# A change to a kernel

A Trainium2 kernel in raw Bass. Each change is traced through the code before it is run; then its result is given, and at the end why.

## The inputs

From the reference program:

~~~python
D_MODEL = 1024
BATCH = 1
SEQ = 256
DEPTH = 2
MIX_WIDTH = D_MODEL
RWKV_WIDTH = MIX_WIDTH // 2
HEAD_SIZE = 64
RWKV_HEADS = RWKV_WIDTH // HEAD_SIZE
DECAY_LORA = 64
AAA_LORA = 64
MV_LORA = 32
GATE_LORA = 128
RWKV_COLS = 3 * RWKV_WIDTH + DECAY_LORA + AAA_LORA + GATE_LORA
POOL_WIDTH = MIX_WIDTH - RWKV_WIDTH
POOL_WINDOWS = (2, 4, 8, 16)
POOL_GROUP = POOL_WIDTH // len(POOL_WINDOWS)
IN_COLS = RWKV_COLS + POOL_WIDTH
GN_EPS = 64e-5
NORM_EPS = 1e-6
N_KEYS = 128
N_EXPERTS = N_KEYS * N_KEYS
PEER_HEADS = 8
PEER_QDIM = 256
PEER_HALF = PEER_QDIM // 2
PEER_TOPK = 16
TOK_BLOCK = 128
N_A_LAYERS = DEPTH // 2
N_B_LAYERS = DEPTH - N_A_LAYERS
D_RNN = D_MODEL
LRU_HEADS = 4
LRU_BLOCK = D_RNN // LRU_HEADS
CONV_WIDTH = 4
LRU_C = 8.0
MLA_HEADS = 16
QK_NOPE = 64
QK_ROPE = 32
V_HEAD = 64
Q_LORA = 384
KV_LORA = 256
ROPE_THETA = 10000.0
Q_BLOCK = 128
ATTN_SCALE = 1.0 / math.sqrt(QK_NOPE + QK_ROPE)
N_EXPERTS_2 = N_KEYS * N_KEYS
PEER_HALF_2 = PEER_QDIM // 2
def setup_inputs(seed=0):
    out = dict(first_inputs(seed))
    for name, value in second_inputs(seed + 1).items():
        if name != "x":
            out[name + "_2"] = value
    return out
def setup_inputs(seed=0):
    import zlib
    import numpy as np
    out = dict(_drawn_inputs(seed))
    spreads = {}
    factors = {'ln1_g': 4.77,
     'w_up': 5.05,
     'a0': 3.014,
     'a_up': 3.254,
     'vres_down': 5.455,
     'vres_mu': 6.845,
     'vres_v0': 5.183,
     'vres_up': 5.301,
     'k_k': 43.416,
     'k_a': 4.692,
     'r_k': 3.383,
     'lnx_g': 23.485,
     'lnx_b': 21.514,
     'pool_scale': 5.471,
     'ln2_g': 3.833,
     'lnf_g': 3.636,
     'norm_mix_g_2': 2.712,
     'norm_ffn_g_2': 3.09,
     'lru_ba_2': 8.0,
     'lru_bx_2': 5.598,
     'kv_ada_b_2': 5.929,
     'kv_norm_g_2': 8.0,
     'mla_kv_latent_g_2': 7.328,
     'mla_q_latent_g_2': 8.0,
     'final_g_2': 7.761}
    for name, (base, spread) in spreads.items():
        noise = np.random.default_rng([zlib.crc32(name.encode()), seed]).standard_normal(out[name].shape)
        drawn = base * np.exp(spread * noise) if base else spread * noise
        out[name] = __import__('jax').numpy.asarray(drawn.astype(out[name].dtype))
    for name, factor in factors.items():
        out[name] = (out[name] * factor).astype(out[name].dtype)
    return out
~~~

## The kernel

This version passes the check below. Parts that the changes do not touch are left out, as marked.

~~~python
from contextlib import ExitStack, contextmanager
import numpy as np
import concourse.bass as bass
from concourse import mybir
F32 = mybir.dt.float32
F32R = mybir.dt.float32r
U32 = mybir.dt.uint32
I32 = mybir.dt.int32
ALU = mybir.AluOpType
ACT = mybir.ActivationFunctionType
AX = mybir.AxisListType
P = 128
T = 256
D = 1024
DC = D // P
# ... lines 16 to 39 left out
for _l in range(4):
    _cols(f"ada_b{_l}", 48)
    _cols(f"mix_g{_l}", 8)
    _cols(f"ffn_g{_l}", 8)
# ... lines 44 to 50 left out
for _n in ("conv_b", "ba", "bx", "lam", "kv_g", "final_g"):
# ... lines 52 to 58 left out
SEGS = {}
FIRST = 16
ADA = {}
def _plan():
    n = w = 0
    for l in range(4):
        mix = [[("in0", 18), ("out0", 8)], [("in1", 19), ("out1", 8)],
               [("lgate", 8), ("lrec", 8), ("lout", 8)],
               [("dkv", 4), ("dq", 3), ("wo", 8)]][l]
# ... lines 68 to 70 left out
        for name, count in mix + [(f"q{l}", 16)]:
            SEGS[name] = (n, count, "w", w)
            n, w = n + count, w + count
        SEGS[f"u{l}"] = (n, KEYS, "u", l)
# ... lines 75 to 78 left out
        SEGS[f"v{l}"] = (n, KEYS, "v", l)
# ... lines 80 to 84 left out
for _name in SEGS:
    TAKEN[_name] = _e
    if _name[0] != "v":
        _e += SEGS[_name][1]
# ... lines 89 to 94 left out
SMALL = {"mix0": 64, "mix1": 128, "mix2": 144, "mix3": 224}
# ... lines 96 to 110 left out
def in_loops(eng, name, a, b, body):
    tiles_in_loops(eng, SEGS[name][0] + a, b - a, lambda n, j, k, i: body(n, j, k + a, i))
def tiles_in_loops(eng, first, count, body):
    k = 0
    while k < count and first + k < RAW:
        body(first + k, first + k, k, None)
        k += 1
    turns = (count - k) // 4
    if turns >= 2:
        with eng.Fori(0, turns) as i:
            for j in range(4):
                body(first + k + j + i * 4, first + k + j, k + j + i * 4, i)
        k += 4 * turns
    while k < count:
        body(first + k, first + k, k, None)
        k += 1
class Seen:
    def __init__(self, eng, chain):
        self.eng, self.chain_sem, self.base, self.here = eng, chain, {}, None
    def __call__(self, sem, k=1):
        if self.here is None:
            self.base[sem.name] = self.base.get(sem.name, 0) + k
            self.eng.wait_ge(sem, self.base[sem.name])
        else:
# ... lines 135 to 137 left out
            self.eng.wait_ge(sem, at if i is None else i * per[sem.name] + at)
    def skip(self, sem, k):
        if self.here is None:
# ... lines 141 to 158 left out
def build(nc, x_in_dram, w_tiles, u_tiles, v_tiles, params, consts, lora, lru_w, mla_w, mla_uv, keys_t, pool_inv,
          positions, out):
    with ExitStack() as ctx:
# ... lines 162 to 174 left out
        mods = sb("mods", [P, 48])
        mod_kv = sb("mod_kv", [P, 16])
# ... lines 177 to 184 left out
        def pcol(name):
            a, n = PCOLS[name]
            return par[:, a:a + n]
# ... lines 188 to 201 left out
        def act_slot(k, i):
            if i is None:
# ... lines 204 to 216 left out
        wide = carve([("w", (DC, T))])["w"]
# ... lines 218 to 360 left out
        def _(sp):
# ... lines 362 to 368 left out
            for name, (first, count, source, s0) in SEGS.items():
                def load(n, j, k, i, name=name, source=source, s0=s0):
                    if i is None and n < RAW:
# ... lines 372 to 382 left out
                if name == "in0":
                    for k in range(count):
# ... lines 385 to 390 left out
                for k in range(min(RAW, count)):
                    load(first + k, first + k, k, None)
                if count > RAW:
                    in_loops(sp, name, RAW, count, load)
            for c in range(DC):
                sp.wait_ge(fin, c + 1)
                sp.dma_start(out[:, c, :], wide[:, c, :]).then_inc(out_done, 16)
            sp.wait_ge(out_done, 16 * DC)
        @block.gpsimd
        def _(pool):
            seen = Seen(pool, chains["pool"])
            def pooling(l):
                pool.wait_ge(small_in, SMALL[f"mix{l}"])
# ... lines 404 to 438 left out
            def fetch_late(l):
                first, count = ADA[l]
                pool.wait_ge(gated, T // 4 * l)
                for t in range(count):
# ... lines 443 to 445 left out
            for l in range(4):
# ... lines 447 to 461 left out
                    a = ml_at("uq")
                    pool.dma_start(arena[:, a:a + 64 * P].rearrange("p (m k) -> p m k", k=P), mla_w).then_inc(small_in, 16)
                    pool.dma_start(ml["uv"], mla_uv).then_inc(small_in, 16)
                    pool.dma_start(ml["posi"].bitcast(I32), positions[0:1, :].broadcast_to([P, T])).then_inc(small_in, 16)
                    for tt in range(TT):
                        pool.dma_start(ml["posqi"][:, tt:tt + 1].bitcast(I32),
                                       positions[0:1, tt * P:(tt + 1) * P].rearrange("a p -> p a")).then_inc(small_in, 16)
                pool.wait_ge(h_split, DC * HSPLIT[f"ffn{l}"])
                pool.dma_start(tk["keys"], keys_t[l]).then_inc(keys_in, 16)
                if l < 3:
                    fetch_late(l + 1)
        @block.scalar
        def _(act):
            seen = Seen(act, chains["act"])
            def upper(n, j, i, name):
                turn = (j // RAW + 1 + FIRST // RAW) if i is None else i + (j // RAW + 1 + FIRST // RAW)
                act.wait_ge(loaded[j % RAW], turn * 16)
# ... lines 479 to 490 stand in the diff
                tiles_in_loops(act, first + 2, count - 2, step)
                for k in (count - 2, count - 1):
                    act.wait_ge(tile_used, first + k + 1)
                    take_out(k, (first + k) % 2).then_inc(taken, 1)
            def at(k):
                return bass.ds(k, 1) if not isinstance(k, int) else slice(k, k + 1)
            def norm():
                seen(ms_ready)
                act.activation(rinv_all, ms_all, ACT.Sqrt).then_inc(root, 1)
            def modulate(shift):
                for c in range(DC):
                    seen(normed)
                    act.activation(h_hi[:, c, :], wide[:, c, :], ACT.Identity, bias=shift[:, c:c + 1]).then_inc(h_up, 1)
            def split_upper(ready):
                for c in range(DC):
                    seen(ready)
                    act.copy(h_hi[:, c, :], wide[:, c, :]).then_inc(h_up, 1)
            def rwkv(l):
                rw = rk["rw"]
                project(f"in{l}", lambda k, b: act.copy(rk["z"][:, at(k), 1:], ps[:, b:b + 1, 0:T]))
                seen(shifted)
                act.activation(rw[0:64, 12, :], rw[0:64, 12, :], ACT.Tanh).then_inc(lora_in, 1)
                act.activation(rw[:, 13, :], rw[:, 13, :], ACT.Sigmoid).then_inc(lora_in, 1)
                seen(lora_mm)
                for g in range(G4):
                    lo, hi = ps[:, 2 + g // 2, (g % 2) * T:(g % 2 + 1) * T], ps[:, 4 + g // 2, (g % 2) * T:(g % 2 + 1) * T]
                    d = act.activation(rk["dec"][:, g, :], lo, ACT.Sigmoid, bias=pcol(f"w0{l}")[:, g:g + 1])
                    act.activation(rk["a"][:, g, :], hi, ACT.Sigmoid, bias=pcol(f"a0{l}")[:, g:g + 1])
                for g in range(G4):
                    ins = act.copy(rk["gate"][:, g, :], ps[:, 6 + g // 2, (g % 2) * T:(g % 2 + 1) * T])
                if l:
                    for g in range(G4):
                        ins = act.activation(rk["tmp"][:, g, :], ps[:, g // 2, (g % 2) * T:(g % 2 + 1) * T], ACT.Sigmoid,
                                             bias=pcol("vres_v0")[:, g:g + 1])
                seen.link(ins)
                act.activation(rk["dec"], rk["dec"], ACT.Exp, scale=-DECAY).then_inc(lora_out, 1)
                seen(hsum)
# ... lines 528 to 533 stand in the diff
                split_upper(mix_ready)
            def chunks(l):
                def out_of(name, k):
                    act.wait_ge(pe_blk, l * PAIR_STEPS + NTH[name, k] + 1)
                    act.copy(pair_at[k][name], pair_bank(NTH[name, k] % 8)).then_inc(blk_copied, 1)
                for name in ("At", "Bt", "Kt", "Vt", "Gm", "XA", "U0"):
                    out_of(name, 0)
# ... lines 541 to 550 stand in the diff
                    act.activation(lr["rg"][:, c, :], ps[:, bank, half], ACT.Sigmoid, bias=pcol("ba")[:, c:c + 1])
                    ins = act.activation(lr["ig"][:, c, :], ps[:, 4 + bank, half], ACT.Sigmoid,
                                         bias=pcol("bx")[:, c:c + 1])
                ins.then_inc(gates_out, 1)
                seen(la_ready)
                act.activation(lr["tau"], lr["la"], ACT.Tanh, scale=-1.0).then_inc(ea_ready, 1)
                act.activation(lr["a"], lr["la"], ACT.Exp).then_inc(ea_ready, 1)
                seen(beta_in)
                act.activation(lr["tau"], lr["tau"], ACT.Sqrt, scale=2.0).then_inc(beta, 1)
                split_upper(mix_ready)
# ... lines 561 to 567 stand in the diff
                act.activation(ml["sin"], ml["sin"], ACT.Sin).then_inc(trig, 1)
# ... lines 569 to 574 stand in the diff
                        seen(pt_mm)
                    s, p, st = (ml[n][:, h % 2] for n in ("s", "p", "st"))
                    for q in range(TT):
                        ins = act.activation(p[:, q, :], s[:, q, :], ACT.Exp, bias=st[:, q:q + 1],
# ... lines 579 to 587 stand in the diff
                    a = 0 if which.startswith("mix") else 24
                    modulate(mods[:, a:a + 8])
            def odd_hots(l):
                away = acc[:, :].rearrange("p (b q k) -> p b q k", b=2, q=4)
                n = T // 8
                def distances(m):
                    if m >= 2:
                        act.wait_ge(weighted, n * l + m - 1)
                    for q in range(4):
                        t = 8 * m + 4 + q
                        ins = act.activation(away[:, m % 2, q, :], iota, ACT.Abs, bias=sel[:, 1, t:t + 1], scale=-1.0)
                    ins.then_inc(away_done, 1)
                def weights(m):
                    act.wait_ge(away_done, n * l + m + 1)
                    if m:
                        act.wait_ge(gates_t, T // 4 * l + 2 * m)
                    for q in range(4):
                        t = 8 * m + 4 + q
                        ins = act.activation(oh2[:, 1, q, :], away[:, m % 2, q, :], ACT.Relu, bias=sel[:, 2, t:t + 1],
                                             scale=minus_w[:, 4 * m + q:4 * m + q + 1])
# ... lines 608 to 613 left out
            def peer(l):
# ... lines 615 to 621 left out
                first = SEGS[name][0]
                def gelu(k, i, b):
                    act.activation(act_slot(k, i), by_quads(ps[:, b, 0:T]), ACT.Gelu).then_inc(taken, 1)
                def step(n, j, k, i):
                    upper(n, j, i, name)
                    gelu(j - first - 2, i, j % 2)
                upper(first, first, None, name)
                upper(first + 1, first + 1, None, name)
# ... lines 630 to 640 left out
                in_loops(act, name, TK_SLOT + 2, KEYS, step)
                for k in (KEYS - 2, KEYS - 1):
                    act.wait_ge(tile_used, first + k + 1)
                    gelu(k, None, (first + k) % 2)
                odd_hots(l)
                name = f"v{l}"
                first = SEGS[name][0]
                act.wait_ge(gated, (T // 4) * (l + 1))
                def upper_gated(k, i, j):
                    act.copy(by_quads(wa_hi[:, j % 4, :]), act_slot(k, i)).then_inc(wah, 1)
                def step(n, j, k, i):
                    upper(n, j, i, name)
                    upper_gated(j - first + 1, i, j + 1)
                upper_gated(0, None, first)
                tiles_in_loops(act, first, KEYS - 1, step)
                upper(first + KEYS - 1, first + KEYS - 1, None, name)
            act.wait_ge(par_in, 32)
            act.activation(c_act[:, 0, :], pcol("c0"), ACT.Silu).then_inc(c_ready, 1)
# ... lines 659 to 674 stand in the diff
        @block.vector
        def _(dve):
            seen = Seen(dve, chains["dve"])
            link = seen.link
            tts, ts, stt, cp = dve.tensor_tensor, dve.tensor_scalar, dve.scalar_tensor_tensor, dve.tensor_copy
            def lower(n, j, name):
# ... lines 681 to 694 stand in the diff
                    lower(first + k, first + k, name)
                    take_out(k - 2, (first + k) % 2).then_inc(taken, 1)
                for k in (count - 2, count - 1):
                    dve.wait_ge(tile_used, first + k + 1)
                    take_out(k, (first + k) % 2).then_inc(taken, 1)
                dve.wait_ge(taken, TAKEN[name] + count)
            def add_bias(l, groups, bank):
                bias = pcol(f"ada_b{l}")
                a, b = 8 * groups[0], 8 * groups[-1] + 8
                if a == 48:
                    return tts(mod_kv[:, :], ps[:, bank, a:b], pcol("kv_ada_b"), ALU.add)
                return tts(mods[:, a:b], ps[:, bank, a:b], bias[:, a:b], ALU.add)
            def first_modulation(l):
                dve.wait_ge(row_turned, TURNED[l - 1] + 2)
                link(add_bias(l, FIRST_GROUPS[l], 5))
            def second_modulation(l):
                dve.wait_ge(row_turned, TURNED[l])
                add_bias(l, SECOND_GROUPS[l], 3).then_inc(mod_ready, 1)
            def fold_first(a, b):
                for k in range(a, b):
                    dve.wait_ge(loaded[k % RAW], 16 * (k // RAW + 1))
                    g, kc = divmod(k, 8)
                    into, c = first_accs[g], c_act[:, 0, kc:kc + 1]
                    if kc == 0:
                        link(ts(into, raw[:, k % RAW, :], c, None, ALU.mult), folded)
                    else:
                        link(stt(into, raw[:, k % RAW, :], c, into, ALU.mult, ALU.add), folded)
            def first_norm():
                dve.wait_ge(x_in, 16)
                square()
                dve.wait_ge(c_ready, 2)
                fold_first(0, 4)
                mean_square()
                fold_first(4, 7)
                inverse_root()
                fold_first(7, FIRST)
# ... lines 731 to 736 stand in the diff
                add_bias(0, SECOND_GROUPS[0], 0)
            def fold_mid(t):
                dve.wait_ge(mid_in[t % 4], 16 * (t // 4 + 1))
                g, kc = divmod(t, 8)
                into, c = first_accs[2 + g], c_act[:, 0, kc:kc + 1]
                if kc == 0:
                    link(ts(into, dve_bufs[t % 4], c, None, ALU.mult), mid_folded)
                else:
                    link(stt(into, dve_bufs[t % 4], c, into, ALU.mult, ALU.add), mid_folded)
            def fold_late(l, g, kc, i):
                at = 64 * (g if i is None else i) + 16 * (kc // 2 + 1) + (0 if i is None else 64 * g)
                dve.wait_ge(ada_in[kc % 2], FOLDS_BEFORE[l] * 8 + at)
                into = late_acc(g if i is None else i + g)
                c, buf = c_act[:, l // 2, kc:kc + 1], fold_bufs[kc % 2]
                if kc == 0:
                    ins = ts(into, buf, c, None, ALU.mult)
                else:
                    ins = stt(into, buf, c, into, ALU.mult, ALU.add)
# ... lines 755 to 762 stand in the diff
                for c in range(0, DC, 2):
                    tts(wide[:, c:c + 2, :], x[:, c:c + 2, :], x[:, c:c + 2, :], ALU.mult).then_inc(squares, 1)
            def mean_square():
                seen(sumsq)
                ts(ms_all, ps[:, 2, 0:T], 1.0 / D, EPS, ALU.mult, ALU.add).then_inc(ms_ready, 1)
            def inverse_root():
                seen(root)
                link(dve.reciprocal(rinv_all, rinv_all))
            def scaled_by(to, g, c, done):
                stt(to[:, c, :], x[:, c, :], g[:, c:c + 1], rinv_all, ALU.mult, ALU.mult).then_inc(done, 1)
            def modulated(shift):
                def lower_of(c):
                    seen(h_up)
                    stt(h_lo[:, c, :], wide[:, c, :], shift[:, c:c + 1], h_hi[:, c, :].bitcast(F32), ALU.add, ALU.subtract)\
                        .then_inc(h_split, 1)
                for c in range(DC):
                    scaled_by(wide, gain, c, normed)
                    if c >= 2:
# ... lines 781 to 789 stand in the diff
                for c in range(DC):
                    seen(h_up)
                    tts(h_lo[:, c, :], wide[:, c, :], h_hi[:, c, :].bitcast(F32), ALU.subtract).then_inc(h_split, 1)
            def rwkv(l):
                z, rw, kk, kp, a, v = rk["z"], rk["rw"], rk["kk"], rk["kp"], rk["a"], rk["rw"][:, 8:12, :]
                r, k, tmp, tmp2 = rw[:, 0:4, :], rw[:, 4:8, :], rk["tmp"], rk["d1"]
                name = f"in{l}"
                first, count = SEGS[name][:2]
# ... lines 798 to 804 stand in the diff
                    lowers(name)
                dve.wait_ge(taken, TAKEN[name] + count)
                link(tts(rw[:, 0:14, :], z[:, 0:14, 0:T], z[:, 0:14, 1:T + 1], ALU.subtract), z_free)
                if l:
                    link(tts(rw[:, 14, :], z[:, 18, 0:T], z[:, 18, 1:T + 1], ALU.subtract))
                for m in range(14 + l):
                    ins = stt(rw[:, m, :], rw[:, m, :], pcol(f"mu{l}")[:, m:m + 1], z[:, m + 4 * (m == 14), 1:],
                              ALU.mult, ALU.add)
                link(ins, shifted)
                if not l:
                    cp(v_first[:, :, :], v)
                for g in range(G4):
                    ins = ts(kk[:, g, :], k[:, g, :], pcol(f"k_k{l}")[:, g:g + 1], None, ALU.mult)
                link(ins)
                seen(lora_out)
                if l:
                    link(tts(v_first[:, :, :], v_first[:, :, :], v, ALU.subtract))
# ... lines 822 to 824 left out
                link(ts(gain[:, 0:4], pcol(f"k_a{l}"), -1.0, 1.0, ALU.mult, ALU.add))
                for g in range(G4):
                    ins = ts(kp[:, g, :], a[:, g, :], pcol(f"k_a{l}")[:, g:g + 1], gain[:, g:g + 1], ALU.mult, ALU.add)
# ... lines 828 to 847 left out
                for g in range(G4):
                    ins = ts(tmp[:, g, :], rk["R"][:, g, :], pcol(f"r_k{l}")[:, g:g + 1], None, ALU.mult)
# ... lines 850 to 903 left out
                for k in both:
                    added("Q", k, "Q", bc(eye))
                def new_state(c):
                    end = rk["Pc"][:, :, c * CH + CH - 1].unsqueeze(2).broadcast_to([P, G4, CH])
                    tts(states[:, c % 2], pair_bank(NTH["W", c // 2] % 8)[:, c % 2], end, ALU.mult)\
                        .then_inc(state_out, 1)
                def read_out(k):
                    cp(chunks_of(rk["y"], k), pair_bank(NTH["Y", k] % 8)).then_inc(state_out, 1)
                sums = l * PAIR_STEPS + NTH["W", 0]
                dve.wait_ge(pe_blk, sums + 1)
                new_state(0)
                dve.wait_ge(pe_blk, sums + 2)
                new_state(1)
                dve.wait_ge(pe_blk, sums + 3)
                read_out(0)
                dve.wait_ge(pe_blk, sums + 4)
                new_state(2)
# ... lines 921 to 926 stand in the diff
                tts(tmp, y, y, ALU.mult).then_inc(hsum_in, 1)
                seen(hsum)
                ts(halves(tmp), ps[:, 4:6, :], 1.0 / 64, GN_EPS, ALU.mult, ALU.add).then_inc(hsum_in, 1)
                seen(hroot)
                link(dve.reciprocal(tmp, tmp))
                link(tts(y, y, tmp, ALU.mult))
                for g in range(G4):
                    ins = ts(y[:, g, :], y[:, g, :], pcol(f"lnx_g{l}")[:, g:g + 1], pcol(f"lnx_b{l}")[:, g:g + 1],
                             ALU.mult, ALU.add)
                link(ins)
                link(tts(y, y, rk["bonus"], ALU.add))
                for g in range(G4):
                    tts(wide[:, g, :], y[:, g, :], rk["gate"][:, g, :], ALU.mult).then_inc(mix_ready, 1)
                seen(pool_mm)
                for g in range(G4):
                    ts(wide[:, 4 + g, :], ps[:, 6 + g // 2, (g % 2) * T:(g % 2 + 1) * T],
                             pcol(f"pool_scale{l}")[:, g:g + 1], None, ALU.mult).then_inc(mix_ready, 1)
                split_lower()
            def lru():
# ... lines 946 to 951 stand in the diff
                dve.wait_ge(taken, TAKEN["lrec"] + 8)
                w = lambda k, c: pcol("conv_w")[:, 8 * k + c:8 * k + c + 1]
                for c in range(DC):
                    ins = ts(xc[:, c, :], rp[:, c, 0:T], w(0, c), pcol("conv_b")[:, c:c + 1], ALU.mult, ALU.add)
                link(ins)
                for k in range(1, 4):
                    for c in range(DC):
                        ins = stt(xc[:, c, :], rp[:, c, k:k + T], w(k, c), xc[:, c, :], ALU.mult, ALU.add)
                    if k < 3:
                        link(ins)
                ins.then_inc(xc_ready, 1)
                link(ts(lr["sp"][:, 2, :], pcol("lam"), -1.0, 0.0, ALU.mult, ALU.max))
# ... lines 964 to 969 stand in the diff
                ins.then_inc(la_ready, 1)
                link(tts(lr["ig"], lr["ig"], xc, ALU.mult))
                seen(ea_ready)
                link(ts(lr["rg"], lr["tau"], 1.0, None, ALU.add))
                link(dve.reciprocal(lr["rg"], lr["rg"]))
                tts(lr["tau"], lr["tau"], lr["rg"], ALU.mult).then_inc(beta_in, 1)
                seen(beta)
                link(tts(lr["ig"], lr["ig"], lr["tau"], ALU.mult))
                seen(ea_ready)
                for c in range(DC):
                    ins = dve.tensor_tensor_scan(lr["hs"][:, c, :], lr["a"][:, c, :], lr["ig"][:, c, :], 0.0,
                                                 ALU.mult, ALU.add)
                    link(ins)
                    tts(wide[:, c, :], lr["gate"][:, c, :], lr["hs"][:, c, :], ALU.mult).then_inc(mix_ready, 1)
# ... lines 984 to 990 stand in the diff
                posf, ang, cos, sin, tmp = ml["posf"], ml["ang"], ml["cos"], ml["sin"], ml["tmp"]
                cp(ml["posq"], ml["posqi"].bitcast(I32))
                link(cp(posf, ml["posi"].bitcast(I32)))
                for tt in range(TT):
                    ins = ts(ml["mask"][:, tt, :], posf, ml["posq"][:, tt:tt + 1], None, ALU.is_le)
                link(ins)
                link(ts(ml["mbias"], ml["mask"], -1.0, -NEG, ALU.add, ALU.mult))
                link(ts(ang, posf, pcol("freq"), None, ALU.mult))
                MAGIC = 12582912.0
                C1, C2 = 6.28125, 0.0019350051879882812
                C3 = 2.0 * np.pi - C1 - C2
                for dst, quarter, add in ((sin, 0.0, 0.0), (cos, 0.25, float(np.pi / 2))):
                    link(ts(tmp[:, 0, :], ang, float(1 / (2 * np.pi)), quarter, ALU.mult, ALU.add))
                    link(ts(tmp[:, 1, :], tmp[:, 0, :], MAGIC, None, ALU.add))
                    link(ts(tmp[:, 1, :], tmp[:, 1, :], MAGIC, None, ALU.subtract))
                    link(stt(dst, tmp[:, 1, :], -C1, ang, ALU.mult, ALU.add))
                    link(stt(dst, tmp[:, 1, :], -C2, dst, ALU.mult, ALU.add))
# ... lines 1008 to 1012 left out
                link(ts(sin, sin, pcol("sign"), None, ALU.mult))
                for lat, n, g in (("ck", 2, "ckv_g"), ("cq", 3, "cq_g")):
# ... lines 1015 to 1019 left out
                    for c in range(n):
                        ins = stt(ml[lat][:, c, :], ml[lat][:, c, :], pcol(g)[:, c:c + 1], ml["rinv"], ALU.mult, ALU.mult)
# ... lines 1022 to 1043 left out
                def scaled(h):
                    s, st = ml["s"][:, h % 2], ml["st"][:, h % 2]
                    seen(sc_mm)
                    link(stt(s, ps[:, 2 + h % 2, :].rearrange("p (q k) -> p q k", q=2), ATT_SCALE, ml["mask"],
                             ALU.mult, ALU.mult))
                    link(tts(s, s, ml["mbias"], ALU.add))
                    link(dve.tensor_reduce(st[:, 4:6], s, AX.X, ALU.max))
                    ts(st[:, 0:2], st[:, 4:6], -1.0, None, ALU.mult).then_inc(sc_ready, 1)
                def weights(h):
                    p, st = ml["p"][:, h % 2], ml["st"][:, h % 2]
                    seen(exp_done)
                    link(dve.reciprocal(st[:, 6:8], st[:, 2:4]))
                    for q in range(TT):
                        ins = ts(p[:, q, :], p[:, q, :], st[:, 6 + q:7 + q], None, ALU.mult)
                    ins.then_inc(p_ready, 1)
                def turned(h):
                    seen(pt_mm)
                    cp(ml["pT"][:, h % 2].rearrange("p a t -> p (a t)"), ps[:, 4 + h % 2, :]).then_inc(pt_out, 1)
# ... lines 1062 to 1067 stand in the diff
                        scaled(h + 1)
                    weights(h)
                    if h >= 1:
                        turned(h - 1)
                    if h >= 3 and h % 2:
                        attended((h - 3) // 2)
                turned(AH - 1)
                attended(AH // 2 - 1)
                split_lower()
            def first8(src, other, val, idx):
                link(dve.max(val[:, 0:8], src))
                dve.max_index(idx[:, 0:8], val[:, 0:8], src)
                return dve.match_replace(other, val[:, 0:8], src, LOWEST)
            def next8(other, val, idx):
                link(dve.max(val[:, 8:16], other))
                return dve.max_index(idx[:, 8:16], val[:, 8:16], other)
            val, idx, idf, cs, ci = tk["val"], tk["idx"].bitcast(U32), tk["idf"], tk["cs"], tk["ci"].bitcast(U32)
            hat, hatu, e, eq = tk["hat"], tk["hatu"].bitcast(U32), tk["e"], tk["eq"]
# ... lines 1086 to 1101 left out
            def choose(l):
                name = f"u{l}"
                first = SEGS[name][0]
# ... lines 1105 to 1110 left out
                for tt in range(TT):
                    for k in range(STEPS):
                        lower(first + STEPS * tt + k, first + STEPS * tt + k, name)
# ... lines 1114 to 1145 left out
                for k in range(a, a + 4):
                    lower(first + k, first + k, name)
                sel_out(1)
                in_loops(dve, name, a + 4, KEYS, lambda n, j, k, i: lower(n, j, name))
# ... lines 1150 to 1180 left out
            def experts_out(l):
                name = f"v{l}"
                first = SEGS[name][0]
                g2 = mods[:, 40:48]
# ... lines 1185 to 1188 left out
                def step(n, j, k, i):
                    lower(n, j, name)
                    lower_gated(k + 1, j - first + 1, i, j + 1)
                lower_gated(0, 0, None, first)
                if l == 3:
                    tiles_in_loops(dve, first, KEYS - 1, step)
                else:
                    groups = ADA[l + 1][1] // 8
                    def steps(a, count, g, i):
                        for k in range(count):
                            s = a + k
                            if i is None:
# ... lines 1201 to 1208 left out
                    if groups == 6:
                        tiles_in_loops(dve, first + 96, KEYS - 1 - 96, lambda n, j, k, i: step(n, j, k + 96, i))
                    else:
                        steps(96, 16, 6, None)
                        steps(112, KEYS - 1 - 112, 7, None)
                lower(first + KEYS - 1, first + KEYS - 1, name)
                dve.wait_ge(tile_used, first + KEYS)
                for tt in range(TT):
                    for half in range(2):
                        ins = cp(sum_sb[:, tt, half * 512:(half + 1) * 512], ps[:, 2 + 2 * tt + half, :])
                ins.then_inc(moe_out, 1)
                for m in range(4):
                    seen(moe_t)
                    for c in range(2):
                        ins = stt(x[:, 2 * m + c, :], ps[:, [6, 7, 0, 1][m], c * T:(c + 1) * T], g2[:, 2 * m + c:2 * m + c + 1],
                                  x[:, 2 * m + c, :], ALU.mult, ALU.add)
                if l in (1, 3):
                    link(ins)
# ... lines 1227 to 1250 stand in the diff
                ins = experts_out(l)
                if l == 1:
                    statistics()
                    for c in range(DC):
                        scaled_by(x, pcol("lnf_g"), c, arena_free)
                    seen(arena_free, DC)
                elif l == 3:
                    statistics()
                    for c in range(DC):
                        scaled_by(wide, pcol("final_g"), c, fin)
                else:
                    link(ins, arena_free)
        @block.tensor
        def _(pe):
            seen = Seen(pe, None)
            mm = pe.matmul
            def products(name, a=0, b=None, fresh=False):
                first, count = SEGS[name][:2]
                def step(n, j, k, i, fresh=False):
                    pe.wait_ge(lo_done, n + 1)
                    if not (TAKEN[name] == 0 and i is None and k < 2):
# ... lines 1272 to 1275 left out
                    for c in range(DC):
                        if fresh:
# ... lines 1278 to 1286 left out
                elif fresh:
                    step(first, first, 0, None, True)
                    a = 1
                in_loops(pe, name, a, b or count, step)
# ... lines 1291 to 1295 left out
            def sum_squares(src, n):
                for c in range(n):
                    if n != DC:
                        if c == 0:
                            seen(squares)
                    elif c % 2 == 0:
                        seen(squares)
                    ins = mm(ps[:, 2, 0:T], ones, src[:, c, :], start=(c == 0), stop=(c == n - 1))
                ins.then_inc(sumsq, 1)
# ... lines 1305 to 1311 left out
            def rwkv(l):
                rw, lw = rk["rw"], rk["lora"]
                products(f"in{l}", fresh=True)
                pe.wait_ge(small_in, SMALL[f"mix{l}"])
# ... lines 1316 to 1437 left out
            def lru():
                products("lgate", fresh=True)
                products("lrec")
                pe.wait_ge(small_in, SMALL["mix2"])
                seen(xc_ready)
                pe.wait_ge(taken, TAKEN["lrec"] + 8)
# ... lines 1444 to 1452 left out
            def attention():
                products("dkv", fresh=True)
                products("dq", fresh=True)
                sum_squares(ml["sq"], 2)
                sum_squares(ml["sq"], 3)
                pe.wait_ge(small_in, SMALL["mix3"])
                seen(lat_in)
                pe.wait_ge(taken, TAKEN["dq"] + 3)
# ... lines 1461 to 1513 left out
            def peer(l):
                products(f"q{l}", fresh=True)
# ... lines 1516 to 1560 left out
                first = SEGS[f"v{l}"][0]
                def step(n, j, k, i):
# ... lines 1563 to 1565 left out
                    one, last = (i is None and k == 0), (i is None and k == KEYS - 1)
                    for tt in range(TT):
                        up = wa_hi[:, b, tt * P:(tt + 1) * P]
                        down = wa_lo[:, b, tt * P:(tt + 1) * P]
                        for half in range(2):
                            cols = slice(half * 512, (half + 1) * 512)
                            o = ps[:, 2 + 2 * tt + half, :]
                            mm(o, up, t_hi[:, j % SPL, cols], start=one, stop=False)
                            mm(o, up, t_lo[:, j % SPL, cols], start=False, stop=False)
                            ins = mm(o, down, t_hi[:, j % SPL, cols], start=False, stop=last)
                    ins.then_inc(tile_used, 1)
                step(first, first, 0, None)
                tiles_in_loops(pe, first + 1, KEYS - 1, lambda n, j, k, i: step(n, j, k + 1, i))
                seen(moe_out)
                for m in range(4):
                    for c in range(2):
                        for tt in range(TT):
                            ins = pe.transpose(ps[:, [6, 7, 0, 1][m], c * T + tt * P:c * T + (tt + 1) * P],
                                               sum_sb[:, tt, (2 * m + c) * P:(2 * m + c + 1) * P], ident)
                    ins.then_inc(moe_t, 1)
# ... lines 1586 to 1596 stand in the diff
                        column_sums(first_accs[g], 5, g)
                else:
                    for g in SECOND_GROUPS[l]:
                        column_sums(late_acc(g), 3, g)
                if l < 2:
                    rwkv(l)
                elif l == 2:
                    lru()
                else:
                    attention()
                products(("out0", "out1", "lout", "wo")[l], fresh=True)
                sum_squares(wide, DC)
                peer(l)
                if l % 2:
                    sum_squares(wide, DC)
def _by_chunk(a, n):
    a = np.asarray(a)
# ... lines 1614 to 1634 left out
def _layout(i):
# ... lines 1636 to 1642 left out
    for l in range(4):
        b = l // 2
        put(f"ada_b{l}", _by_chunk(i["ada_b_2" if b else "ada_b"][l % 2], 48))
        put(f"mix_g{l}", _by_chunk(i["norm_mix_g_2" if b else "ln1_g"][l % 2], 8))
        put(f"ffn_g{l}", _by_chunk(i["norm_ffn_g_2" if b else "ln2_g"][l % 2], 8))
# ... lines 1648 to 1661 left out
    put("kv_g", _by_chunk(i["kv_norm_g_2"], 8))
# ... lines 1663 to 1730 left out
~~~

## The check

Each version is built for the chip and then run in the instruction-level simulator with its race detector on. The run must end, and the outputs must be finite and agree with the reference within bounds. A version can fail by a data race, a semaphore race, a deadlock, NaN or inf, wrong values, a read of memory that it has not written, or a refusal by the build. The simulator fills memory that was never written with NaN and refuses most reads of bytes that still belong to an earlier tile.

## Change 1, to the kernel above

~~~diff
--- before.py
+++ after.py
@@ -479,12 +479,15 @@
                 if j >= SPL:
                     act.wait_ge(tile_used, n - SPL + 1)
                 act.copy(t_hi[:, j % SPL, :], raw[:, j % RAW, :]).then_inc(hi_done, 1)
+            def ahead(name):
+                first = SEGS[name][0]
+                upper(first, first, None, name)
+                upper(first + 1, first + 1, None, name)
             def uppers(name):
-                tiles_in_loops(act, *SEGS[name][:2], lambda n, j, k, i: upper(n, j, i, name))
+                first, count = SEGS[name][:2]
+                tiles_in_loops(act, first + 2, count - 2, lambda n, j, k, i: upper(n, j, i, name))
             def project(name, take_out):
                 first, count = SEGS[name][:2]
-                upper(first, first, None, name)
-                upper(first + 1, first + 1, None, name)
                 def step(n, j, k, i):
                     upper(n, j, i, name)
                     take_out(k, j % 2).then_inc(taken, 1)
@@ -528,6 +531,7 @@
                 act.activation(rk["tmp"].rearrange("p (b g) t -> p b (g t)", b=2), ps[:, 2:4, :], ACT.Sqrt)\
                     .then_inc(hroot, 1)
                 chunks(l)
+                ahead(f"out{l}")
                 seen(hsum_in, 4)
                 act.activation(rk["tmp"], rk["tmp"], ACT.Sqrt).then_inc(hroot, 1)
                 seen(hsum, 3)
@@ -541,10 +545,12 @@
                     out_of(name, 1)
             def lru():
                 project("lgate", lambda k, b: act.activation(lr["gate"][:, at(k), :], ps[:, b:b + 1, 0:T], ACT.Gelu))
+                ahead("lrec")
                 project("lrec", lambda k, b: act.copy(lr["rp"][:, at(k), 3:], ps[:, b:b + 1, 0:T]))
                 seen(sp_a)
                 seen.link(act.activation(lr["sp"][:, 1, :], lr["sp"][:, 0, :], ACT.Exp, scale=-1.0))
                 act.activation(lr["sp"][:, 1, :], lr["sp"][:, 1, :], ACT.Ln, bias=ones[:, 0:1]).then_inc(sp_b, 1)
+                ahead("lout")
                 seen(gates_mm)
                 for c in range(DC):
                     bank, half = c // 2, slice((c % 2) * T, (c % 2 + 1) * T)
@@ -561,7 +567,7 @@
             def attention():
                 project("dkv", lambda k, b: act.copy(
                     ml["ck"][:, k, :] if k < 2 else ml["krz"][:, k - 2, :], ps[:, b, 0:T]))
-                modulate_for("mix3")
+                modulate_for("mix3", "dq")
                 project("dq", lambda k, b: act.copy(ml["cq"][:, k, :], ps[:, b, 0:T]))
                 seen(ang_ready, 2)
                 act.activation(ml["cos"], ml["cos"], ACT.Sin)
@@ -569,6 +575,7 @@
                 for _ in range(2):
                     seen(ms_ready)
                     act.activation(ml["rinv"], ml["rinv"], ACT.Sqrt).then_inc(root, 1)
+                ahead("wo")
                 for h in range(AH):
                     seen(sc_ready)
                     if h >= 2:
@@ -579,9 +586,13 @@
                                              accum_out=st[:, 2 + q:3 + q])
                     ins.then_inc(exp_done, 1)
                 split_upper(av_out)
-            def modulate_for(which):
+            def modulate_for(which, then):
+                if which != "mix0":
+                    ahead(then)
                 if which != "mix3":
                     norm()
+                if which == "mix0":
+                    ahead(then)
                 if which == "kv":
                     modulate(mod_kv[:, 0:8])
                 else:
@@ -659,16 +670,16 @@
             act.activation(c_act[:, 1, :], pcol("c1"), ACT.Silu).then_inc(c_ready, 1)
             for l in range(4):
                 if l == 3:
-                    modulate_for("kv")
+                    modulate_for("kv", "dkv")
                     attention()
                 else:
-                    modulate_for(f"mix{l}")
+                    modulate_for(f"mix{l}", ("in0", "in1", "lgate")[l])
                     if l < 2:
                         rwkv(l)
                     else:
                         lru()
                 uppers(("out0", "out1", "lout", "wo")[l])
-                modulate_for(f"ffn{l}")
+                modulate_for(f"ffn{l}", f"q{l}")
                 peer(l)
                 if l % 2:
                     norm()
@@ -681,14 +692,17 @@
                 dve.wait_ge(hi_done, n + 1)
                 tts(t_lo[:, j % SPL, :], raw[:, j % RAW, :], t_hi[:, j % SPL, :].bitcast(F32),
                     ALU.subtract).then_inc(lo_done, 1)
+            def ahead(name):
+                first = SEGS[name][0]
+                lower(first, first, name)
+                lower(first + 1, first + 1, name)
             def lowers(name):
-                tiles_in_loops(dve, *SEGS[name][:2], lambda n, j, k, i: lower(n, j, name))
+                first, count = SEGS[name][:2]
+                tiles_in_loops(dve, first + 2, count - 2, lambda n, j, k, i: lower(n, j, name))
             def at(k):
                 return bass.ds(k, 1) if not isinstance(k, int) else slice(k, k + 1)
             def add_products(name, gate):
                 first, count = SEGS[name][:2]
-                lower(first, first, name)
-                lower(first + 1, first + 1, name)
                 def take_out(k, b):
                     return stt(x[:, k, :], ps[:, b, 0:T], gate[:, k:k + 1], x[:, k, :], ALU.mult, ALU.add)
                 for k in range(2, count):
@@ -731,6 +745,7 @@
                 dve.wait_ge(row_turned, 2)
                 link(tts(mods[:, 0:16], ps[:, 5, 0:16], pcol("ada_b0")[:, 0:16], ALU.add))
                 link(stt(gain[:, :], mods[:, 8:16], 1.0, pcol("mix_g0"), ALU.add, ALU.mult))
+                ahead("in0")
                 modulated(mods[:, 0:8])
             def late_modulation():
                 dve.wait_ge(row_turned, 6)
@@ -755,8 +770,10 @@
                 ins.then_inc(late_folded, 1)
                 done = g * 8 + kc + 1 if i is None else i * 8 + (g * 8 + kc + 1)
                 dve.wait_ge(late_folded, done + FOLDS_BEFORE[l])
-            def statistics():
+            def statistics(then=None):
                 square()
+                if then:
+                    ahead(then)
                 mean_square()
                 inverse_root()
             def square():
@@ -781,9 +798,13 @@
                         lower_of(c - 2)
                 lower_of(DC - 2)
                 lower_of(DC - 1)
-            def norm(g, scale, shift, fresh=True):
-                if fresh:
-                    statistics()
+            def norm(g, scale, shift, then, modulation=None):
+                if then == "dq":
+                    ahead(then)
+                else:
+                    statistics(then)
+                if modulation is not None:
+                    first_modulation(modulation)
                 link(stt(gain[:, :], scale, 1.0, g, ALU.add, ALU.mult))
                 modulated(shift)
             def split_lower():
@@ -798,7 +819,8 @@
                 link(dve.memset(z[:, :, 0:1], 0.0))
                 if l == 0:
                     for m in range(count):
-                        lower(first + m, first + m, name)
+                        if m >= 2:
+                            lower(first + m, first + m, name)
                         if m < 16:
                             fold_mid(m)
                 else:
@@ -921,6 +943,7 @@
                 dve.wait_ge(pe_blk, sums + 5)
                 read_out(1)
                 y = rk["y"]
+                ahead(f"out{l}")
                 seen(hsum)
                 halves = lambda b: b.rearrange("p (b g) t -> p b (g t)", b=2)
                 link(stt(halves(y), ps[:, 2:4, :], -1.0 / 64, halves(y), ALU.mult, ALU.add))
@@ -946,6 +969,7 @@
                 rp, xc = lr["rp"], lr["xc"]
                 lowers("lgate")
                 link(dve.memset(rp[:, :, 0:3], 0.0))
+                ahead("lrec")
                 lowers("lrec")
                 link(ts(lr["sp"][:, 0, :], pcol("lam"), -1.0, None, ALU.mult))
                 tts(lr["sp"][:, 0, :], lr["sp"][:, 0, :], pcol("lam"), ALU.max).then_inc(sp_a, 1)
@@ -964,6 +988,7 @@
                 seen(sp_b)
                 link(tts(lr["sp"][:, 2, :], lr["sp"][:, 2, :], lr["sp"][:, 1, :], ALU.add))
                 link(ts(lr["sp"][:, 3, :], lr["sp"][:, 2, :], -8.0, None, ALU.mult))
+                ahead("lout")
                 seen(gates_out)
                 for c in range(DC):
                     ins = ts(lr["la"][:, c, :], lr["rg"][:, c, :], lr["sp"][:, 3, c:c + 1], None, ALU.mult)
@@ -984,7 +1009,7 @@
                 split_lower()
             def attention():
                 lowers("dkv")
-                norm(pcol("mix_g3"), mods[:, 8:16], mods[:, 0:8], fresh=False)
+                norm(pcol("mix_g3"), mods[:, 8:16], mods[:, 0:8], "dq")
                 lowers("dq")
                 dve.wait_ge(taken, TAKEN["dq"] + 3)
                 dve.wait_ge(small_in, SMALL["mix3"])
@@ -1062,6 +1087,7 @@
                 def attended(pair):
                     seen(av_mm)
                     cp(wide[:, pair, :], ps[:, 6 + pair % 2, 0:T]).then_inc(av_out, 1)
+                ahead("wo")
                 scaled(0)
                 for h in range(AH):
                     if h + 1 < AH:
@@ -1227,24 +1253,22 @@
                 return ins
             dve.wait_ge(par_in, 32)
             for l in range(4):
-                if l:
-                    first_modulation(l)
                 if l == 3:
-                    norm(pcol("kv_g"), mod_kv[:, 8:16], mod_kv[:, 0:8])
+                    norm(pcol("kv_g"), mod_kv[:, 8:16], mod_kv[:, 0:8], "dkv", 3)
                     second_modulation(l)
                     attention()
                 else:
                     if l == 0:
                         first_norm()
                     else:
-                        norm(pcol(f"mix_g{l}"), mods[:, 8:16], mods[:, 0:8])
+                        norm(pcol(f"mix_g{l}"), mods[:, 8:16], mods[:, 0:8], ("in0", "in1", "lgate")[l], l)
                         second_modulation(l)
                     if l < 2:
                         rwkv(l)
                     else:
                         lru()
                 add_products(("out0", "out1", "lout", "wo")[l], mods[:, 16:24])
-                norm(pcol(f"ffn_g{l}"), mods[:, 32:40], mods[:, 24:32])
+                norm(pcol(f"ffn_g{l}"), mods[:, 32:40], mods[:, 24:32], f"q{l}")
                 lowers(f"q{l}")
                 choose(l)
                 gates(l)
@@ -1586,11 +1610,11 @@
             pe.wait_ge(par_in, 32)
             seen(c_ready, 2)
             for l in range(4):
+                sum_squares(wide, DC)
                 if l:
                     pe.wait_ge(late_folded, FOLDS_BEFORE[l + 1])
                     for g in FIRST_GROUPS[l]:
                         column_sums(late_acc(g), 5, g)
-                sum_squares(wide, DC)
                 if l == 0:
                     for g in range(2):
                         pe.wait_ge(folded, 8 * g + 8)
~~~

### Trace

1. Hunks, in order.
 - ACT `ahead(name)` converts tiles 0 and 1 of a segment into `t_hi`. `uppers` starts at tile 2, and `project` loses its first two `upper` calls.
 - ACT `ahead` calls are added for `out{l}`, `lrec`, `lout` and `wo`. `modulate_for` gains `then`, for `in*`, `lgate`, `dkv`, `dq` and `q*`.
 - DVE gets the same `ahead` through `lower` (`t_lo`, `lo_done`). `lowers` starts at tile 2, and `add_products` loses two `lower` calls.
 - `first_norm` calls `ahead("in0")`, and `statistics(then)` puts it after `square`. `norm` takes `then` and `modulation`, and `first_modulation` moves behind the statistics.
 - `rwkv(0)` skips `lower` for m<2. Further DVE `ahead` calls go to `out{l}`, `lrec`, `lout` and `wo`.
 - PE: `sum_squares` (bank 2) moves in front of the first `column_sums` (bank 5).

2. Is each tile converted exactly once on each engine?
 - ACT: in0, in1 and lgate come through `modulate_for("mix{l}", …)`. dkv comes through "kv", dq through "mix3" and q through "ffn". lrec, out, lout and wo are direct.
 - DVE: in0 comes in `first_norm`. in1, lgate, dkv and q come in `statistics(then)`, and dq in the `then == "dq"` branch. lrec, out, lout and wo are direct.
 - The remainders are `lowers`/`uppers`/`project` from tile 2, `if m >= 2` in layer 0, and `for k in range(2, count)` in `add_products`.
 - The `peer` lines that project q are left out. Either helper, `project` or `uppers`, would now skip exactly two tiles, which matches. The u and v paths call `upper` and `lower` themselves and are untouched.
 - The queue order of segments is the same on both engines, so the cumulative `hi_done` and `lo_done` still equal n+1 at tile n.

3. Loop arithmetic.
 - A loop trip advances n by 4 and `turn` by 1, so RAW is 4.
 - `out0`: six tiles remain, `turns = 6 // 4 = 1`, so all are unrolled with integer n.
 - q: 14 remain, three trips of four cover k=2..13, and tiles 14 and 15 follow unrolled. In the middle trip i=1, j=first+2 gives n=first+6, slot (first+2)%4 and turn one higher: the right load.
 - in0: tiles 2 and 3 have `first + k < RAW` and are unrolled; 14 remain from tile 4 as before. in1: 17 remain, four trips and one tail tile. No tile is lost.

4. Is the early ring write safe against PE? `upper` waits `tile_used >= n - SPL + 1` before writing `t_hi[j % SPL]`. `lower` waits `hi_done >= n + 1`, so the `t_lo` slot inherits that wait. The raw slot waits for its `loaded` turn. All these waits are inside the moved functions and so move with them.

5. Deadlock at layer 0? ACT does `norm()` (gives `root`) before `ahead("in0")`. That is needed: the in0 loads reuse raw slots of the 16 first tiles, and DVE folds tiles 7 to 15 only after `inverse_root`, which waits on `root`.
 - DVE then waits `row_turned` 2, supplied by PE after `folded`, and does `ahead("in0")` with `hi_done` 1 and 2 from ACT. After that come `modulated` and `normed`, for which ACT is waiting. No cycle among the visible waits.

6. Deadlock at later layers? For mix1, ACT does `ahead("in1")` and then waits `ms_ready`. DVE does `square`, then `lower` of in1, then waits `sumsq`.
 - ACT needs only loads and v0 tiles already used; DVE has passed `dve.wait_ge(tile_used, first + KEYS)`.
 - PE goes to `sum_squares` first and meets `squares`. Then it waits `late_folded`, already produced inside `experts_out`. `first_modulation` then finds `row_turned`.
 - Had PE kept its old order there would still be no loop, since the folds precede. The order chosen also keeps the two `sum_squares` of layers 1 and 3 paired with the right `squares`.

7. Deadlock inside the mixers?
 - ffn: ACT finishes `uppers(out)` and may wait on out tiles used. DVE feeds them in `add_products` before reaching `statistics("q")`.
 - dq: ACT has waited `tile_used` on all four dkv tiles in `project`. DVE `ahead("dq")` waits only for ACT's conversion, and then issues `normed`.
 - out: ACT converts after `chunks`, before `seen(hsum_in, 4)`. DVE converts after `read_out(1)`, before the next `hsum` work. ACT's tiles wait on in-tiles PE finished long before.
 - lout: ACT signals `sp_b` before `ahead`, and DVE sees `sp_b` before its own. wo: both precede head 0. Each wait has a producer that is already past or free to run.

8. Does an earlier `lo_done` let PE start too soon? Formerly `lo_done` for out0 tile 0 followed DVE's `split_lower`.
 - The call is `products(…, fresh=True)`, whose fresh path takes the activations chunk by chunk; its inner waits are partly left out. Mix chunk `h_split` 1 is issued by `split_lower`, after all DVE reads of banks 2 to 7, and after `h_up` from ACT's `split_upper`, which follows ACT's bank reads.
 - lrec is not fresh, but its `ahead` comes after `lowers("lgate")`, and its bank handover is by `taken`, not `lo_done`.

9. For in1, `lo_done` 0 and 1 now precede `memset(z[:, :, 0:1])`. Could ACT's take-out of tile 0 race it? ACT writes `rk["z"][:, k, 1:]`, the memset column 0: disjoint bytes. The lgate take-out writes `lr["gate"]`, while the memset is of `rp[:, :, 0:3]` and still precedes lrec.

10. The moved `first_modulation`: `mods[:, 0:16]` or `mod_kv` is written, linked, then read by `stt(gain…)`. ACT reads the shift only after `normed`, issued later. The experts' `mods[:, 40:48]` lies apart.
 - Banks: DVE reads bank 2 in `mean_square` while PE writes bank 5. The PSUM rule of the Trainium skill forbids two engines on one bank and quadrant at once; these banks differ. Bank 5's earlier reader, the `sum_sb` copy, is closed by `moe_out`. Layer 0 already runs `sum_squares` and then the sums into 5.

11. Does `square` overwrite something the delayed column sums still read? It writes `wide`. The `SECOND_GROUPS` sums already ran after `square` and read the same linear `late_acc`, which argues against overlap. The definition of `late_acc` is left out, so groups 6 and 7 of layer 3 are not shown directly.
 - `x` as `square`'s input is closed by `link(ins, arena_free)` or `seen(arena_free, DC)`; the removed `row_turned` wait was not what ordered it.

12. Weighing: no printed line yields a cycle, a missing tile or a race. The riskiest access is the early `t_hi`/`t_lo` write, closed by `act.wait_ge(tile_used, n - SPL + 1)`. Next is PE's earlier start on out tiles, for which `h_split` is the guard. The residue is hidden storage such as `late_acc`. The forecast is that the version would pass.

Verdict before the run: it passes the check (chance of passing: 82 in 100).

### Result

The version passed the check. It also gave the right result on a Trainium2 chip.

## Why change 1 passed

A near version deadlocked:

~~~text
DeadlockException: Deadlock detected!
simulate(): machine quiescent with 53 timeline(s) still parked — deadlock:
  core 0 I-1053: parked on SemWait { wait: SyncWait { sync_type: semaphore, id: 112, ant_name: Some("folded"), wait_mode: sem_ge_imm, wait_value: Some(12), wait_reg: None }, receive_overhead_ns: 8 }
  core 0 I-12834: parked on SemWait { wait: SyncWait { sync_type: semaphore, id: 112, ant_name: Some("folded"), wait_mode: sem_ge_imm, wait_value: Some(8), wait_reg: None }, receive_overhead_ns: 29 }
[cut]
~~~

From that version to this one:

~~~diff
--- before.py
+++ after.py
@@ -588,7 +588,10 @@
                 split_upper(av_out)
             def modulate_for(which, then):
-                ahead(then)
+                if which != "mix0":
+                    ahead(then)
                 if which != "mix3":
                     norm()
+                if which == "mix0":
+                    ahead(then)
                 if which == "kv":
                     modulate(mod_kv[:, 0:8])
~~~

The weakest place is the layer 0 start on ACT. The raw ring has RAW slots, and the first FIRST loads of it are ada tiles that DVE folds, so tile 0 of `in0` reaches `raw` only after later folds free its slot. DVE runs `fold_first(4, 7)`, then `inverse_root()`, which waits `seen(root)`, and only then `fold_first(7, FIRST)`. `root` comes from ACT's `norm()`. The line that keeps it right is `if which == "mix0": ahead(then)`, placed after `norm()`. `ms_ready` is issued by `mean_square()` before that wait, so `norm()` can finish.

In the near version `ahead(then)` stood before `norm()` for every case. ACT then waits in `upper` on `loaded`, never issues `root`, and DVE stops after 7 folds.

The message agrees: one instruction is parked on `folded` 8, likely PE at `pe.wait_ge(folded, 8 * g + 8)` with g = 0, and another on `folded` 12, whose lines are left out. Neither value can be met at 7.

The rule comes from the code: a cycle of waits. The Trainium skill's page "PSUM — Partial Sum Buffer" adds that ScalarE's queue is strict FIFO, so `norm()` cannot overtake the parked copy. The other `ahead` calls have producers already past or free to run.

The trace in hindsight. The forecast was right. Step 5 decided it: it names the very cycle of the near version, with `norm()` before `ahead("in0")` because DVE folds tiles 7 to 15 only after `root`. Recounted: 4 + 3 = 7 folds before `inverse_root()`; out 8 - 2 = 6, one turn, unrolled; q 16 - 2 = 14, three trips and two tail tiles; in1 19 - 2 = 17, four trips and one.



Steps 2 (q projection in `peer`), 6 (late folds inside `experts_out`), 8 (inner waits of the fresh path) and 11 (`late_acc` storage) rested partly on left-out lines. The passing run, race detector on, settles those doubts for the simulator; the chip result shows right values there too.

To carry over. When conversion of the next segment's tiles is moved ahead of another instruction on an in-order queue, check whether the load it waits for needs a buffer slot that another engine frees only after a signal issued by that later instruction.
